# A change to a kernel

A Trainium2 kernel in Tile. Each change is traced through the code before it is run; then its result is given, and at the end why.

## The inputs

From the reference program:

~~~python
D_MODEL = 1024
BATCH = 1
SEQ = 2048
DEPTH = 1
CHUNK = 64
GROUP_W = 512
N_GROUPS = 3
D_MIX = N_GROUPS * GROUP_W
H_A = 4
DH_A = GROUP_W // H_A
CONV_K = 4
POOL_WINDOWS = (2, 4, 8, 16)
N_POOL = len(POOL_WINDOWS)
DC_B = GROUP_W // N_POOL
H_C = 4
DH_C = GROUP_W // H_C
N_MEM = 256
EPS = 1e-6
_SIZES = (2 * GROUP_W, GROUP_W, GROUP_W, GROUP_W, 2 * H_A, GROUP_W, GROUP_W, GROUP_W, GROUP_W)
N_IN = sum(_SIZES)
_OFFS = tuple(int(v) for v in np.cumsum(_SIZES)[:-1])
kernel_name = "hybrid_mlstm_pool_memattn_block"
_drawn_inputs = setup_inputs
def setup_inputs(seed: int = 0) -> dict:
    key = jax.random.key(seed)
    ks = jax.random.split(key, 16)
    nrm = jax.random.normal
    f32 = jnp.float32
    x = nrm(ks[0], (BATCH, SEQ, D_MODEL), f32)
    mem = nrm(ks[1], (BATCH, N_MEM, D_MODEL), f32)
    norm_g = 1.0 + 0.1 * nrm(ks[2], (DEPTH, D_MODEL), f32)
    w_in = nrm(ks[3], (DEPTH, D_MODEL, N_IN), f32) * D_MODEL ** -0.5
    b_i = 0.1 * nrm(ks[4], (DEPTH, H_A), f32)
    b_f = jnp.linspace(3.0, 6.0, H_A, dtype=f32)[None, :] + 0.1 * nrm(ks[5], (DEPTH, H_A), f32)
    b_gates = jnp.concatenate([b_i, b_f], axis=-1)
    conv_w = nrm(ks[6], (DEPTH, CONV_K, 2 * GROUP_W), f32) * CONV_K ** -0.5
    conv_b = 0.02 * nrm(ks[7], (DEPTH, 2 * GROUP_W), f32)
    mlstm_norm_g = 1.0 + 0.1 * nrm(ks[8], (DEPTH, GROUP_W), f32)
    pool_w = nrm(ks[9], (DEPTH, N_POOL, DC_B, DC_B), f32) * DC_B ** -0.5
    pool_scale = 1.0 + 0.1 * nrm(ks[10], (DEPTH, GROUP_W), f32)
    mem_norm_g = 1.0 + 0.1 * nrm(ks[11], (DEPTH, D_MODEL), f32)
    w_mem_kv = nrm(ks[12], (DEPTH, D_MODEL, 2 * GROUP_W), f32) * D_MODEL ** -0.5
    w_out = nrm(ks[13], (DEPTH, D_MIX, D_MODEL), f32) * D_MIX ** -0.5
    final_norm_g = 1.0 + 0.1 * nrm(ks[14], (D_MODEL,), f32)
    return {"x": x, "mem": mem, "norm_g": norm_g, "w_in": w_in, "b_gates": b_gates,
            "conv_w": conv_w, "conv_b": conv_b, "mlstm_norm_g": mlstm_norm_g,
            "pool_w": pool_w, "pool_scale": pool_scale, "mem_norm_g": mem_norm_g,
            "w_mem_kv": w_mem_kv, "w_out": w_out, "final_norm_g": final_norm_g}
def setup_inputs(seed=0):
    import zlib
    import numpy as np
    out = dict(_drawn_inputs(seed))
    spreads = {}
    factors = {'conv_b': 24.902, 'mem_norm_g': 8.0, 'mlstm_norm_g': 4.166, 'pool_scale': 4.37}
    for name, (base, spread) in spreads.items():
        noise = np.random.default_rng([zlib.crc32(name.encode()), seed]).standard_normal(out[name].shape)
        drawn = base * np.exp(spread * noise) if base else spread * noise
        out[name] = __import__('jax').numpy.asarray(drawn.astype(out[name].dtype))
    for name, factor in factors.items():
        out[name] = (out[name] * factor).astype(out[name].dtype)
    return out
~~~

## The kernel

This version passes the check below. Parts that the changes do not touch are left out, as marked.

~~~python
import math
from contextlib import ExitStack
import numpy as np
import concourse.bacc as bacc
import concourse.bass as bass
import concourse.tile as tile
from concourse import mybir
from concourse.bass_utils import run_bass_kernel_spmd
from concourse.masks import make_identity
F32 = mybir.dt.float32
F32R = mybir.dt.float32r
AF = mybir.ActivationFunctionType
ALU = mybir.AluOpType
AX = mybir.AxisListType
P = 128
SEQ = 2048
D = 1024
KD = D // P
NB = 4
BW = SEQ // NB
NT = SEQ // P
H = 4
GW = 512
NMEM = 256
MT = NMEM // P
KO = 3 * GW // P
WINS = (2, 4, 8, 16)
EPS = 1e-6
TOKW = (256, 256, 256, 256, 256, 264)
BIG = 1e30
SC = 1.0 / math.sqrt(P)
C_NG, C_MG, C_CW, C_CB, C_OG, C_RAT, NCOL = 0, 8, 16, 48, 56, 64, 128
def hybrid_block(tc, xT, xn, memT, wch, wtok, wtokg, wkm, wvm, wo, pw, cols, bg, gf, out):
    nc = tc.nc
    V, A, G, T = nc.vector, nc.scalar, nc.gpsimd, nc.tensor
    dma = nc.sync.dma_start
    NC_ = NT * H
    def r32(t):
        return t.bitcast(F32)
    now = [0]
    due = []
    def later(n, fn):
        due.append((now[0] + n, fn))
    def tick():
        now[0] += 1
        ready = [f for t, f in due if t <= now[0]]
        due[:] = [(t, f) for t, f in due if t > now[0]]
        for f in ready:
            f()
    def flush():
        while due:
            tick()
    def pool(name, bufs=1, side="left"):
        cm = tc.tile_pool(name=name, bufs=bufs, side=side, reuse_waits="tile")
        return cm, cm.__enter__()
    def close(cm):
        cm.__exit__(None, None, None)
    with ExitStack() as outer:
        cp = outer.enter_context(tc.tile_pool(name="cp", bufs=1))
        dp = outer.enter_context(tc.tile_pool(name="dp", bufs=1, space=bass.MemoryType.DRAM))
        ps = outer.enter_context(tc.tile_pool(name="ps", bufs=2, space=bass.MemoryType.PSUM))
# ... lines 62 to 68 stand in the diff
        mask = const([P, P], "mask")
        mhalf = const([P, 4], "mhalf")
        bgb = const([P, 8], "bgb")
        rt = const([P, NT], "rt")
        rm = const([P, MT], "rm")
        gat = const([P, NT, 8], "gat")
        tcols = const([P, 3, NC_], "tcols")
        decay = const([P, NC_], "decay")
        halo = const([P, 8, 4], "halo")
        d_qk = [dp.tile([P, 4, 8, P], F32, name=f"d_qk{b}", tag=f"d_qk{b}") for b in range(NB)]
        d_y = [dp.tile([P, 4, 8, P], F32, name=f"d_y{b}", tag=f"d_y{b}") for b in range(NB)]
# ... lines 80 to 86 stand in the diff
        make_identity(nc, ident)
        G.memset(mask, 0.0)
# ... lines 89 to 116 stand in the diff
            T.matmul(po, al, bh, start=False, stop=last)
        def rsqrt_mean(dst, src, w, n):
            ms = small([P, 16], "ms")
            V.tensor_scalar(ms[:, :w], src, 1.0 / n, EPS, ALU.mult, ALU.add)
            G.tensor_tensor(dst, ms[:, :w], mhalf[:, :w], ALU.pow)
        def sum_rows(acc, w):
            pr = bank([P, 4], "aux")
            for i in range(w):
                T.matmul(pr[:, i:i + 1], acc[:, i * P:(i + 1) * P], ones[:, 0:1], start=True, stop=True)
            return pr
        def diag(src_cols, w):
            dg = misc([P, 4, P], "dg")
            for i in range(w):
                V.tensor_scalar(dg[:, i], ident, src_cols[:, i:i + 1], None, ALU.mult)
            return dg
        def bcast_rows(dst, dg, w):
            pb = bank([P, 4, P], "aux")
            T.matmul(pb[:, :w], ones, dg[:, :w], start=True, stop=True)
            A.activation(dst, pb[:, :w].rearrange("p a b -> p (a b)"), AF.Copy)
        wshape = [P, KD, P]
# ... lines 137 to 143 stand in the diff
                proj_k(pp, W, b, k)
                if k == 3:
                    tick()
# ... lines 147 to 193 stand in the diff
                if k == 2 and prev is not None:
# ... lines 195 to 217 stand in the diff
        vml = kp.tile([P, MT, GW], F32R, name="vml", tag="k3")
        dma(bgb, bg.partition_broadcast(P))
        def tev(name, w=256):
            return misc([P, w], name, tag="tev", bufs=2)
        mh, ml = [], []
        pvm = [bank([P, GW], "pt") for _ in range(MT)]
        def mem_load():
            macc = tev("macc")
            for i in range(4):
                mh.append(misc([P, 2, NMEM], f"mh{i}", F32R))
                ml.append(misc([P, 2, NMEM], f"ml{i}", F32R))
                raw = misc([P, 2, NMEM], "mraw")
                dma(raw, memT[2 * i:2 * i + 2].rearrange("k p m -> p k m"))
                for q in range(2):
                    k = 2 * i + q
                    g = col[:, C_MG + k:C_MG + k + 1]
                    A.activation(mh[i][:, q], raw[:, q], AF.Copy, scale=g)
                    V.scalar_tensor_tensor(ml[i][:, q], raw[:, q], g, r32(mh[i][:, q]), ALU.mult, ALU.subtract)
                    if k == 0:
                        V.tensor_tensor(macc, raw[:, q], raw[:, q], ALU.mult)
                    else:
                        V.tensor_tensor(raw[:, q], raw[:, q], raw[:, q], ALU.mult)
                        V.tensor_tensor(macc, macc, raw[:, q], ALU.add)
            def norm():
                rsqrt_mean(rm, sum_rows(macc, MT)[:, :MT], MT, D)
                dg = diag(rm, MT)
                later(2, lambda: bcast_rows(rmb, dg, MT))
            later(1, norm)
        def mem_k(h):
            W = load_w(wkm[h], wshape, V)
            def go():
                pp = bank([P, NMEM], "aux")
# ... lines 250 to 256 left out
        def mem_v(q):
            W = load_w(wvm[q], [P, 2, GW], V)
            def go():
                for i in range(MT):
                    for kk in range(2):
                        k = 2 * q + kk
                        sl = slice(i * P, (i + 1) * P)
# ... lines 264 to 271 left out
        def gate_stats():
# ... lines 273 to 294 left out
            def s1():
                for dst, t in ((igT, igc), (lfT, lf)):
                    pt = bank([NC_, P], "aux")
# ... lines 298 to 302 left out
            def s2():
                pt = bank([1, 2, NC_], "aux")
                T.matmul(pt[:, 0], bT[:, P - 1:P], ident[:NC_, :NC_], start=True, stop=True)
                T.matmul(pt[:, 1], cm[:, P - 1:P], ident[:NC_, :NC_], start=True, stop=True)
                V.tensor_copy(rows[:, 0:2], pt)
                V.tensor_tensor(gm, gm, bL, ALU.add)
                V.memset(mp_[:, 0:H], 0.0)
                for h in range(H):
                    s = lambda r: r.rearrange("p (c h) -> p h c", h=H)[:, h]
                    V.tensor_tensor_scan(s(mn), s(bL), s(gm), 0.0, ALU.add, ALU.max)
                V.tensor_copy(mp_[:, H:], mn[:, :NC_ - H])
                V.tensor_tensor(dc, bL, mp_, ALU.add)
                V.tensor_tensor(dc, dc, mn, ALU.subtract)
            def s3():
                pt = bank([P, NC_], "aux")
                T.matmul(pt, ones[0:1], dc, start=True, stop=True)
                A.activation(decay, pt, AF.Exp)
                pt = bank([NC_, 1], "aux")
                T.matmul(pt, mp_, ones[0:1, 0:1], start=True, stop=True)
                V.tensor_copy(mpc[:NC_], pt)
                V.tensor_scalar(Am, cm, mpc[:NC_], None, ALU.max)
                A.activation(Em, Am, AF.Exp, scale=-1.0, bias=mpc[:NC_])
                V.tensor_scalar(nal[:NC_], Am[:, P - 1:P], -1.0, None, ALU.mult)
                A.activation(wT, aT, AF.Exp, bias=nal[:NC_])
                V.tensor_tensor(fl, Am, bT, ALU.add)
                A.activation(fl, fl, AF.Exp, scale=-1.0)
                V.tensor_scalar(fl, fl, math.sqrt(P), None, ALU.mult)
                dma(d_a, Am)
                dma(d_e, Em)
            def s4():
                pt = bank([P, 3, NC_], "aux")
                for i, t in enumerate((aT, wT, fl)):
                    T.transpose(pt[:, i], t, ident[:NC_, :NC_])
# ... lines 336 to 379 stand in the diff
                zs.append(z)
                tick()
            return zs
        def emit_y(slot, b, pp, z):
# ... lines 384 to 424 stand in the diff
            qh = misc([P, BW], "qh", F32R)
            ql = misc([P, BW], "ql", F32R)
            A.activation(qh, q, AF.Copy)
            V.tensor_tensor(ql, q, r32(qh), ALU.subtract)
            pes, pts, tt = [], [], []
            def scores(half):
                pS = bank([P, 2, NMEM], "aux")
                for i in range(2):
                    sl = slice((2 * half + i) * P, (2 * half + i + 1) * P)
                    mm3(pS[:, i], qh[:, sl], ql[:, sl], kmh[:, h], kml[:, h], True, True)
                nm = small([P, 2], "nmx")
                V.tensor_reduce(nm, pS, AX.X, ALU.max)
                V.tensor_scalar(nm, nm, -SC, None, ALU.mult)
                pe = misc([P, 2, NMEM], "pe")
                sm = small([P, 2], "smx")
                for i in range(2):
                    A.activation(pe[:, i], pS[:, i], AF.Exp, scale=SC, bias=nm[:, i:i + 1], accum_out=sm[:, i:i + 1])
                V.reciprocal(sm, sm)
                for i in range(2):
                    V.tensor_scalar(pe[:, i], pe[:, i], sm[:, i:i + 1], None, ALU.mult)
                pes.append(pe)
            def transposes(half):
                if half == 0:
                    pts.extend(bank([P, BW], "pt") for _ in range(MT))
                for m in range(MT):
                    for i in range(2):
                        o = (2 * half + i) * P
                        T.transpose(pts[m][:, o:o + P], pes[half][:, i, m * P:(m + 1) * P], ident)
                if half == 1:
                    for m in range(MT):
                        th = misc([P, BW], "th", F32R)
                        tl = misc([P, BW], "tl", F32R)
                        A.activation(th, pts[m], AF.Copy)
# ... lines 458 to 464 stand in the diff
                emit_y(4 + h, b, po, z)
            later(1, lambda: scores(0))
            later(2, lambda: scores(1))
# ... lines 468 to 537 stand in the diff
            dma(qk, d_qk[b][:, cc])
            Ab = st([P, H, P], "Ab")
            dma(Ab, d_a[hs].partition_broadcast(P))
# ... lines 541 to 546 stand in the diff
            dma(gz.rearrange("p a h d -> p (a h d)"), d_tok[c][:, GW:3 * GW])
            loaded[c] = qk, Ab, Eb, vt, gz
        def cell(c):
            qk, Ab, Eb, vt, gz = loaded.pop(c)
            hs = slice(c * H, (c + 1) * H)
            G.tensor_tensor(Ab, Ab, mask.unsqueeze(1).to_broadcast([P, H, P]), ALU.add)
            Dm = st([P, H, P], "Dm")
            for h in range(H):
                A.activation(Dm[:, h], Ab[:, h], AF.Exp, scale=-1.0, bias=aS[:, c * H + h:c * H + h + 1])
# ... lines 556 to 562 stand in the diff
                pS = bank([P, H, P], "aux")
                for h in range(H):
                    T.matmul(pS[:, h], qk[:, H + h], qk[:, h], start=True, stop=True)
                V.tensor_tensor(Dm, pS, Dm, ALU.mult)
            def s_kt():
                pK = bank([P, H, P], "aux")
                for h in range(H):
                    T.transpose(pK[:, h], qk[:, H + h], ident)
                V.tensor_tensor(kw, pK, wS[:, hs].unsqueeze(2).to_broadcast([P, H, P]), ALU.mult)
            def s_num(half):
                pN.append(bank([P, 2, 256], "pt"))
                for i in range(2):
                    h = 2 * half + i
                    if c > 0:
                        T.matmul(pN[half][:, i, 0:P + 1], Eb[:, h], Co[:, h], start=True, stop=False)
                    T.matmul(pN[half][:, i, 0:P + 1], Dm[:, h], vt[:, h], start=c == 0, stop=True)
            def s_kv(half):
                pC = bank([P, 2, 256], "aux")
                for i in range(2):
                    T.matmul(pC[:, i, 0:P + 1], kw[:, 2 * half + i], vt[:, 2 * half + i], start=True, stop=True)
                for i in range(2):
                    h = 2 * half + i
                    if c == 0:
                        V.tensor_copy(Cw[:, h], pC[:, i, 0:P + 1])
                    else:
                        V.scalar_tensor_tensor(Cw[:, h], Co[:, h], decay[:, c * H + h:c * H + h + 1],
                                               pC[:, i, 0:P + 1], ALU.mult, ALU.add)
            def s_h():
                rec = st([P, H], "rec")
# ... lines 592 to 599 left out
                sq = st([P, P], "sq")
                for h in range(H):
                    V.scalar_tensor_tensor(hh[:, h], pN[h // 2][:, h % 2, 0:P], rec[:, h:h + 1], gz[:, 0, h], ALU.mult, ALU.mult)
                    A.activation(sq, hh[:, h], AF.Square, accum_out=ss[:, h:h + 1])
                V.tensor_scalar(ss, ss, 1.0 / P, EPS, ALU.mult, ALU.add)
                G.tensor_tensor(ss, ss, mhalf[:, 0:H], ALU.pow)
                for h in range(H):
                    V.scalar_tensor_tensor(hh[:, h], hh[:, h], ss[:, h:h + 1], gz[:, 1, h], ALU.mult, ALU.mult)
            def s_y():
                pY = bank([P, H, P], "aux")
                for h in range(H):
                    T.transpose(pY[:, h], hh[:, h], ident)
                yh = st([P, H, P], "yah", F32R)
                yl = st([P, H, P], "yal", F32R)
                A.activation(yh, pY, AF.Copy)
                V.tensor_tensor(yl, pY, r32(yh), ALU.subtract)
                yas[c] = yh, yl
            later(1, s_scores)
            if c < NT - 1:
                later(2, s_kt)
            def nums():
                s_num(0)
                s_num(1)
                s_h()
            later(3, nums)
            if c < NT - 1:
                later(4, lambda: s_kv(0))
                later(5, lambda: s_kv(1))
            later(13, s_y)
# ... lines 629 to 657 stand in the diff
                    tick()
                for i in range(8, KO):
                    out_k(c, i, yas[c])
                    tick()
            else:
                flush()
                for n in range(2):
                    for i in range(8, KO):
# ... lines 666 to 672 stand in the diff
    win, wkv, wout = f("w_in")[0], f("w_mem_kv")[0], f("w_out")[0]
    cc = np.ascontiguousarray
    def chtile(w, c0):
        return w[:, c0:c0 + P].reshape(KD, P, P).transpose(1, 0, 2).reshape(P, D)
    chs = [j * P for j in range(8)] + [o + j * P for o in (2568, 3080, 3592, 4104) for j in range(4)]
    wch = np.stack([chtile(win, c) for c in chs]).reshape(24, P, KD, P)
    def moving(w, nk):
        kk = w.shape[0] // P // nk
        return w.reshape(kk, nk, P, w.shape[1]).transpose(0, 2, 1, 3).reshape(kk, P, nk * w.shape[1])
    wtok = np.stack([moving(win[:, 1024 + 256 * n:1280 + 256 * n], 4) for n in range(5)])
    wtokg = moving(win[:, 2304:2568], 4)
    wkm = np.stack([chtile(wkv, h * P) for h in range(H)]).reshape(H, P, KD, P)
    wvm = moving(wkv[:, GW:], 2).reshape(4, P, 2, GW)
    tr = lambda v, n: v.reshape(n, P).T
    ratio = np.array([[w / min(t + 1, w) for t in range(16)] for w in WINS], x.dtype).reshape(1, 64)
    cols = np.concatenate([
        tr(f("norm_g")[0], KD), tr(f("mem_norm_g")[0], KD),
        f("conv_w")[0].reshape(4, 8, P).transpose(2, 1, 0).reshape(P, 32), tr(f("conv_b")[0], 8),
        tr(f("mlstm_norm_g")[0], 4), tr(f("pool_scale")[0], 4), np.broadcast_to(ratio, (P, 64))], axis=1)
    pw = f("pool_w")[0].transpose(1, 0, 2)
    return {
        "xT": cc(x.T.reshape(KD, P, SEQ)), "xn": cc(x), "memT": cc(mem.T.reshape(KD, P, NMEM)),
        "wch": cc(wch), "wtok": cc(wtok), "wtokg": cc(wtokg), "wkm": cc(wkm), "wvm": cc(wvm),
        "wo": cc(wout.reshape(KO, P, D)), "pw": cc(pw), "cols": cc(cols),
        "bg": cc(f("b_gates")[0]), "gf": cc(f("final_norm_g")),
    }
def kernel(**inputs):
    arrays = {f"in_{n}_dram": a for n, a in _layout(inputs).items()}
# ... lines 701 to 707 stand in the diff
~~~

## The check

Each version is built for the chip and then run in the instruction-level simulator with its race detector on. The run must end, and the outputs must be finite and agree with the reference within bounds. A version can fail by a data race, a semaphore race, a deadlock, NaN or inf, wrong values, a read of memory that it has not written, or a refusal by the build. The simulator fills memory that was never written with NaN and refuses most reads of bytes that still belong to an earlier tile. Tile gives a tile its slot at its first write; tiles of one tag take their slots in the order in which the code first writes them, while other ready work may be reordered; a deadlock over slots is found when the kernel is built.

## Change 1, to the kernel above

~~~diff
--- before.py
+++ after.py
@@ -62,7 +62,7 @@
         def const(shape, name, dtype=F32):
             return cp.tile(shape, dtype, name=name, tag=name)
         def bank(shape, tag):
-            return ps.tile(list(shape), F32, name=tag, tag=tag, bufs=4 if tag == "mm" else 2)
+            return ps.tile(list(shape), F32, name=tag, tag=tag, bufs={"mm": 3, "pv": 1}.get(tag, 2))
         col = const([P, NCOL], "col")
         ident = const([P, P], "ident")
         ones = const([P, P], "ones")
@@ -80,7 +80,6 @@
         d_tok = [dp.tile([P, 3 * GW], F32, name=f"d_t{t}", tag=f"d_t{t}") for t in range(NT)]
         d_a = dp.tile([NC_, P], F32, name="d_a", tag="d_a")
         d_e = dp.tile([NC_, P], F32, name="d_e", tag="d_e")
-        dma(col, cols)
         V.memset(ones, 1.0)
         V.memset(mhalf, -0.5)
         V.memset(halo, 0.0)
@@ -89,28 +88,35 @@
         G.affine_select(out=mask, in_=mask, compare_op=ALU.is_ge, fill=BIG, base=0,
                         pattern=[[1, P]], channel_multiplier=-1)
         xcm, xp = pool("xp", side="right")
-        xh = [xp.tile([P, SEQ], F32R, name=f"xh{k}", tag=f"xh{k}") for k in range(KD)]
-        xl = [xp.tile([P, SEQ], F32R, name=f"xl{k}", tag=f"xl{k}") for k in range(KD)]
+        xs = [[xp.tile([P, 2, BW], F32R, name=f"x{b}_{k}", tag=f"x{b * KD + k}") for k in range(KD)] for b in range(NB)]
         bcm, bp = pool("bp")
         rbc = bp.tile([P, SEQ], F32, name="rbc", tag="rbc")
         rmb = bp.tile([P, NMEM], F32, name="rmb", tag="rmb")
         pwh = bp.tile([P, 4, P], F32R, name="pwh", tag="pwh")
         pwl = bp.tile([P, 4, P], F32R, name="pwl", tag="pwl")
         pools = {}
-        def misc(shape, name, dtype=F32, tag="m", bufs=None):
+        TAGS = {
+            "xr": ("xr", 4), "sq": ("sq", 2), "dg": ("dg", 1), "text": ("text", 2), "cacc": ("cacc", 2),
+            "mraw": ("mraw", 1),
+            "q": ("q", 1), "qh": ("qh", 2), "ql": ("ql", 2), "pe": ("pe", 4), "th": ("th", 2), "tl": ("tl", 2), "y": ("y", 2),
+            "p": ("q", 1), "phi": ("qh", 2), "plo": ("ql", 2), "usum": ("pe", 4), "uext": ("th", 2), "pwr": ("y", 2),
+        }
+        def misc(shape, name, dtype=F32, tag=None, bufs=None):
+            if tag is None:
+                tag, bufs = TAGS.get(name.rstrip("0123456789"), ("m", None))
             return pools["m"].tile(shape, dtype, name=name, tag=tag, bufs=bufs)
         def small(shape, name):
             return pools["m"].tile(shape, F32, name=name, tag="s" + "_".join(map(str, shape)), bufs=4)
-        def split(raw, shape, lo_eng, name="w"):
-            hi = pools["w"].tile(shape, F32R, name="whi", tag="whi")
-            lo = pools["w"].tile(shape, F32R, name="wlo", tag="wlo")
+        def split(raw, shape, lo_eng, wp):
+            hi = wp.tile(shape, F32R, name="whi", tag="whi")
+            lo = wp.tile(shape, F32R, name="wlo", tag="wlo")
             A.activation(hi, raw, AF.Copy)
             lo_eng.tensor_tensor(lo, raw, r32(hi), ALU.subtract)
             return hi, lo
-        def load_w(src, shape, lo_eng):
-            raw = pools["w"].tile(shape, F32, name="wraw", tag="wraw", bufs=1)
+        def load_w(src, shape, lo_eng, wp=None):
+            raw = wb.tile(shape, F32, name="wraw", tag="wraw", bufs=1)
             dma(raw, src)
-            return split(raw, shape, lo_eng)
+            return split(raw, shape, lo_eng, wp or wb)
         def mm3(po, ah, al, bh, bl, first, last):
             T.matmul(po, ah, bh, start=first, stop=False)
             T.matmul(po, ah, bl, start=False, stop=False)
@@ -137,7 +143,7 @@
         def blk(b):
             return slice(b * BW, (b + 1) * BW)
         def proj_k(pp, W, b, k):
-            mm3(pp, W[0][:, k], W[1][:, k], xh[k][:, blk(b)], xl[k][:, blk(b)], k == 0, k == KD - 1)
+            mm3(pp, W[0][:, k], W[1][:, k], xs[b][k][:, 0], xs[b][k][:, 1], k == 0, k == KD - 1)
         def proj(W, b):
             pp = bank([P, BW], "mm")
             for k in range(KD):
@@ -147,47 +153,67 @@
             return pp
         def evac_qk(j, b, pp):
             t = misc([P, BW + 4], "text")
-            V.tensor_copy(t[:, 0:3], halo[:, j, 0:3])
+            G.tensor_copy(t[:, 0:3], halo[:, j, 0:3])
             V.tensor_tensor(t[:, 3:BW + 3], pp, rbc[:, blk(b)], ALU.mult)
-            V.tensor_copy(halo[:, j, 0:3], t[:, BW:BW + 3])
+            G.tensor_copy(halo[:, j, 0:3], t[:, BW:BW + 3])
             w = lambda i: col[:, C_CW + 4 * j + i:C_CW + 4 * j + i + 1]
             c = misc([P, BW], "cacc")
-            V.tensor_scalar(c, t[:, 3:BW + 3], w(3), col[:, C_CB + j:C_CB + j + 1], ALU.mult, ALU.add)
+            if j < NG0:
+                V.tensor_scalar(c, t[:, 3:BW + 3], w(3), col[:, C_CB + j:C_CB + j + 1], ALU.mult, ALU.add)
+            else:
+                A.activation(c, t[:, 3:BW + 3], AF.Identity, scale=w(3), bias=col[:, C_CB + j:C_CB + j + 1])
             for i in (2, 1, 0):
                 V.scalar_tensor_tensor(c, t[:, i:i + BW], w(i), c, ALU.mult, ALU.add)
             A.activation(c, c, AF.Silu)
-            dma(d_qk[b][:, :, j, :], c.rearrange("p (a b) -> p a b", a=4))
+            nc.scalar.dma_start(d_qk[b][:, :, j, :], c.rearrange("p (a b) -> p a b", a=4))
         kcm, kp = pool("kp")
-        wcm, pools["w"] = pool("wa", 4)
+        wcm, wb = pool("wb", 2)
+        acm, wa = pool("wa", 2)
         mcm, pools["m"] = pool("m0", 12)
         NG0 = 3
         def load_x(b, k, acc):
             xr = misc([P, BW], "xr")
             dma(xr, xT[k, :, blk(b)])
             g = col[:, C_NG + k:C_NG + k + 1]
-            A.activation(xh[k][:, blk(b)], xr, AF.Copy, scale=g)
-            V.scalar_tensor_tensor(xl[k][:, blk(b)], xr, g, r32(xh[k][:, blk(b)]), ALU.mult, ALU.subtract)
+            xt = xs[b][k]
+            A.activation(xt[:, 0], xr, AF.Copy, scale=g)
+            V.scalar_tensor_tensor(xt[:, 1], xr, g, r32(xt[:, 0]), ALU.mult, ALU.subtract)
             if k == 0:
                 A.activation(acc, xr, AF.Square)
             else:
                 sq = misc([P, BW], "sq")
-                A.activation(sq, xr, AF.Square)
+                if k % 4 == 3:
+                    V.tensor_tensor(sq, xr, xr, ALU.mult)
+                else:
+                    A.activation(sq, xr, AF.Square)
                 G.tensor_tensor(acc, acc, sq, ALU.add)
         w0 = []
-        accs = {0: misc([P, BW], "acc")}
+        for j in range(NG0):
+            wp = wb if j < 2 else wa
+            raw = kp.tile(wshape, F32, name=f"w0raw{j}", tag=f"k{j}")
+            hi = wp.tile(wshape, F32R, name="whi", tag="whi")
+            lo = wp.tile(wshape, F32R, name="wlo", tag="wlo")
+            w0.append((hi, lo, raw))
+        def prep_w0(j, half):
+            hi, lo, raw = w0[j]
+            sl = slice(4 * half, 4 * half + 4)
+            dma(raw[:, sl], wch[j, :, sl])
+            A.activation(hi[:, sl], raw[:, sl], AF.Copy)
+            V.tensor_tensor(lo[:, sl], raw[:, sl], r32(hi[:, sl]), ALU.subtract)
+        acc2 = kp.tile([P, 2, BW], F32, name="acc2", tag="k3")
+        accs = [acc2[:, b % 2] for b in range(NB)]
+        prep_w0(0, 0)
+        dma(col, cols)
         for k in range(KD):
-            if k < NG0:
-                raw = kp.tile(wshape, F32, name=f"w0raw{k}", tag=f"k{k}")
-                dma(raw, wch[k])
-                w0.append(split(raw, wshape, V))
             load_x(0, k, accs[0])
+            if k < 5:
+                prep_w0(*((1, 0), (2, 0), (0, 1), (1, 1), (2, 1))[k])
         prev = None
         for b in range(NB):
-            if b + 1 < NB:
-                accs[b + 1] = misc([P, BW], "acc")
+            if b == 0:
                 for k in range(KD):
-                    load_x(b + 1, k, accs[b + 1])
-            pps = [bank([P, BW], "mm"), bank([P, BW], "pt" if b % 2 else "mm"), bank([P, BW], "pt" if b % 2 else "mm")]
+                    load_x(1, k, accs[1])
+            pps = [bank([P, BW], t) for t in (("pt", "pt", "pv") if b % 2 else ("mm", "mm", "mm"))]
             for k in range(KD):
                 for W, pp in zip(w0, pps):
                     proj_k(pp, W, b, k)
@@ -195,23 +221,36 @@
                     bcast_rows(rbc[:, blk(b - 1)], prev[0], 4)
                     for j, pp in enumerate(prev[1]):
                         evac_qk(j, b - 1, pp)
+                        if b + 1 < NB:
+                            for kk in ((0, 1, 2), (3, 4, 5), (6, 7))[j]:
+                                load_x(b + 1, kk, accs[b + 1])
             pr = sum_rows(accs[b], 4)
             rsqrt_mean(rt[:, 4 * b:4 * b + 4], pr, 4, D)
             prev = diag(rt[:, 4 * b:4 * b + 4], 4), pps
-        W = load_w(wch[NG0], wshape, G)
+            if b == 1:
+                nextW = load_w(wch[NG0], wshape, G, wa)
+        W = nextW
         for b in range(NB):
             pp = proj(W, b)
+            if b == 1:
+                nextW = load_w(wch[NG0 + 1], wshape, G)
             if b == 0:
                 bcast_rows(rbc[:, blk(NB - 1)], prev[0], 4)
                 for j, qq in enumerate(prev[1]):
                     evac_qk(j, NB - 1, qq)
             evac_qk(NG0, b, pp)
+        def load_tok(n, wp):
+            w = TOKW[n]
+            src = wtokg if w == 264 else wtok[n]
+            return [load_w(src[q].rearrange("p (k w) -> p k w", k=4), [P, 4, w], (G, V)[q], wp) for q in range(2)]
         for j in range(NG0 + 1, 8):
-            W = load_w(wch[j], wshape, G)
+            W = nextW
             for b in range(NB):
                 evac_qk(j, b, proj(W, b))
+                if b == 1:
+                    nextW = load_w(wch[j + 1], wshape, G, wb if j < 5 else wa) if j < 7 else load_tok(0, wb)
         close(mcm)
-        mcm, pools["m"] = pool("m1", 10)
+        mcm, pools["m"] = pool("m1", 8)
         kmh = kp.tile([P, H, NMEM], F32R, name="kmh", tag="k0")
         kml = kp.tile([P, H, NMEM], F32R, name="kml", tag="k1")
         vmh = kp.tile([P, MT, GW], F32R, name="vmh", tag="k2")
@@ -336,44 +375,55 @@
                 V.tensor_copy(tcols, pt)
             for i, f in enumerate((s1, s2, s3, s4)):
                 later(3 * i + 3, f)
-        for n in (0, 5, 1, 2, 3, 4):
+        order = (0, 5, 1, 2, 3, 4)
+        for idx, n in enumerate(order):
             w = TOKW[n]
-            src = wtokg if w == 264 else wtok[n]
-            Ws = [load_w(src[q].rearrange("p (k w) -> p k w", k=4), [P, 4, w], (G, V)[q]) for q in range(2)]
-            if n == 0:
-                mem_load()
+            Ws = nextW
             for t in range(NT):
                 pp = bank([P, w], "mm")
-                sl = slice(t * P, (t + 1) * P)
+                sl = slice(t % 4 * P, (t % 4 + 1) * P)
                 for k in range(KD):
                     W = Ws[k // 4]
-                    mm3(pp, xh[k][:, sl], xl[k][:, sl], W[0][:, k % 4], W[1][:, k % 4], k == 0, k == KD - 1)
+                    xt = xs[t // 4][k]
+                    mm3(pp, xt[:, 0, sl], xt[:, 1, sl], W[0][:, k % 4], W[1][:, k % 4], k == 0, k == KD - 1)
                 ev = tev("tev")
                 A.activation(ev, pp[:, :256], (AF.Copy, AF.Sigmoid, AF.Silu)[n // 2], scale=rt[:, t:t + 1])
-                dma(d_tok[t][:, n * 256:(n + 1) * 256], ev)
+                nc.scalar.dma_start(d_tok[t][:, n * 256:(n + 1) * 256], ev)
                 if w == 264:
                     V.scalar_tensor_tensor(gat[:, t], pp[:, 256:264], rt[:, t:t + 1], bgb, ALU.mult, ALU.add)
                 tick()
-                if n == 0 and 2 <= t < 10:
+                if idx == 0 and t == 4:
+                    mem_load()
+                if idx == 1 and 2 <= t < 10:
                     if t % 2 == 0:
                         mem_k(t // 2 - 1)
                     else:
                         mem_v(t // 2 - 1)
+                if t == 12:
+                    nextW = load_tok(order[idx + 1], (wa, wb)[idx % 2]) if idx < 5 else load_w(wch[20], wshape, G)
             if w == 264:
                 gate_stats()
         flush()
         close(mcm)
-        close(wcm)
+        close(acm)
         mcm, pools["m"] = pool("m2", 15)
-        wcm, pools["w"] = pool("wb", 2)
+        wseq = [wch[i + h] for h in range(4) for i in (20, 16)] + [wch[i + g] for g in (3, 2, 1, 0) for i in (12, 8)]
+        wseq = iter(wseq[1:])
+        wnext = [nextW]
+        def prefetch():
+            src = next(wseq, None)
+            wnext.append(load_w(src, wshape, G) if src is not None else None)
         pwr = misc([P, 4, P], "pwr")
         dma(pwr, pw)
         A.activation(pwh, pwr, AF.Copy)
         V.tensor_tensor(pwl, pwr, r32(pwh), ALU.subtract)
-        def gate(W, nm):
+        def gate(nm):
             zs = []
+            W = wnext.pop(0)
             for b in range(NB):
                 pp = proj(W, b)
+                if b == 1:
+                    prefetch()
                 z = misc([P, BW], nm, tag="z", bufs=5)
                 V.tensor_tensor(z, pp, rbc[:, blk(b)], ALU.mult)
                 A.activation(z, z, AF.Silu)
@@ -384,41 +434,34 @@
             y = misc([P, BW], "y")
             V.tensor_tensor(y, pp, z, ALU.mult)
             dma(d_y[b][:, :, slot, :], y.rearrange("p (a b) -> p a b", a=4))
-        HL = 15
-        uhalo = const([P, 16], "uhalo")
-        for g, win in enumerate(WINS):
-            zs = gate(load_w(wch[12 + g], wshape, G), "zb")
-            W = load_w(wch[8 + g], wshape, G)
-            for b in range(NB):
-                pp = proj(W, b)
-                u = misc([P, BW + 16], "uext")
-                if b == 0:
-                    G.memset(u[:, 0:HL], 0.0)
-                else:
-                    G.tensor_copy(u[:, 0:HL], uhalo[:, 0:HL])
-                V.tensor_tensor(u[:, HL:HL + BW], pp, rbc[:, blk(b)], ALU.mult)
-                if b + 1 < NB:
-                    G.tensor_copy(uhalo[:, 0:HL], u[:, BW:BW + HL])
-                src, step = u, 1
-                while step < win:
-                    s = misc([P, BW + 16], "usum")
-                    o = HL - (win - 2 * step)
-                    G.tensor_tensor(s[:, o:HL + BW], src[:, o:HL + BW], src[:, o - step:HL + BW - step], ALU.add)
-                    src, step = s, 2 * step
-                if b == 0:
-                    V.tensor_tensor(src[:, HL:HL + 16], src[:, HL:HL + 16], col[:, C_RAT + 16 * g:C_RAT + 16 * g + 16], ALU.mult)
-                p = misc([P, BW], "p")
-                V.scalar_tensor_tensor(p, src[:, HL:HL + BW], 1.0 / win, u[:, HL:HL + BW], ALU.mult, ALU.subtract)
-                phi = misc([P, BW], "phi", F32R)
-                plo = misc([P, BW], "plo", F32R)
-                A.activation(phi, p, AF.Copy)
-                V.tensor_tensor(plo, p, r32(phi), ALU.subtract)
-                def pool_mm(g=g, b=b, phi=phi, plo=plo, z=zs[b]):
-                    py = bank([P, BW], "aux")
-                    mm3(py, pwh[:, g], pwl[:, g], phi, plo, True, True)
-                    emit_y(g, b, py, z)
-                later(4, pool_mm)
-                tick()
+        korder = [8, 7, 9, 6, 10, 5, 11, 4, 0, 1, 2, 3]
+        woh, wol = {}, {}
+        def prep_wo(i):
+            k = korder[i]
+            if i < 8:
+                raw = wb.tile([P, D], F32, name="woraw", tag=("wraw", "whi", "wlo")[i % 3], bufs=1 if i % 3 == 0 else 2)
+            else:
+                raw = xp.tile([P, D], F32, name="woraw", tag=f"x{22 + i % 2}")
+            dma(raw, wo[k])
+            slot = 2 * i if i < 8 else 2 * i + 8
+            woh[k] = xp.tile([P, D], F32R, name=f"woh{k}", tag=f"x{slot}")
+            wol[k] = xp.tile([P, D], F32R, name=f"wol{k}", tag=f"x{slot + 1}")
+            if k >= 8:
+                A.activation(woh[k], raw, AF.Copy)
+                G.tensor_tensor(wol[k], raw, r32(woh[k]), ALU.subtract)
+            else:
+                g = col[:, C_OG + k:C_OG + k + 1]
+                A.activation(woh[k], raw, AF.Copy, scale=g)
+                V.scalar_tensor_tensor(wol[k], raw, g, r32(woh[k]), ALU.mult, ALU.subtract)
+        def load_y(c):
+            b, cc = divmod(c, 4)
+            yr = xp.tile([P, 8, P], F32, name="yr", tag="x16")
+            dma(yr, d_y[b][:, cc])
+            yh = xp.tile([P, 8, P], F32R, name="ybh", tag=f"x{17 + c % 2}")
+            yl = xp.tile([P, 8, P], F32R, name="ybl", tag=f"x{19 + c % 2}")
+            A.activation(yh, yr, AF.Copy)
+            G.tensor_tensor(yl, yr, r32(yh), ALU.subtract)
+            return yh, yl
         def attend(h, b, pp, z):
             q = misc([P, BW], "q")
             V.tensor_tensor(q, pp, rbc[:, blk(b)], ALU.mult)
@@ -458,7 +501,7 @@
                         V.tensor_tensor(tl, pts[m], r32(th), ALU.subtract)
                         tt.append((th, tl))
             def pv():
-                po = bank([P, BW], "mm")
+                po = bank([P, BW], "pv")
                 sl = slice(h * P, (h + 1) * P)
                 for m in range(MT):
                     mm3(po, vmh[:, m, sl], vml[:, m, sl], tt[m][0], tt[m][1], m == 0, m == MT - 1)
@@ -468,70 +511,91 @@
             later(3, lambda: transposes(0))
             later(4, lambda: transposes(1))
             later(5, pv)
+        ybs = {}
         for h in range(H):
-            zs = gate(load_w(wch[20 + h], wshape, G), "zc")
-            W = load_w(wch[16 + h], wshape, G)
+            zs = gate("zc")
+            W = wnext.pop(0)
             for b in range(NB):
                 attend(h, b, proj(W, b), zs[b])
-                if (h, b) != (H - 1, NB - 1):
-                    tick()
-        close(xcm)
-        ocm, op = pool("op", side="right")
-        woh = [op.tile([P, D], F32R, name=f"woh{k}", tag=f"woh{k}") for k in range(KO)]
-        wol = [op.tile([P, D], F32R, name=f"wol{k}", tag=f"wol{k}") for k in range(KO)]
-        gfb = op.tile([P, D], F32, name="gfb", tag="gfb")
-        korder = [8, 4, 9, 5, 10, 6, 11, 7, 0, 1, 2, 3]
-        def prep_wo(i):
-            k = korder[i]
-            raw = pools["w"].tile([P, D], F32, name="woraw", tag=("wraw", "whi", "wlo")[i % 3], bufs=1 if i % 3 == 0 else 2)
-            dma(raw, wo[k])
-            if k >= 8:
-                A.activation(woh[k], raw, AF.Copy)
-                G.tensor_tensor(wol[k], raw, r32(woh[k]), ALU.subtract)
-            else:
-                g = col[:, C_OG + k:C_OG + k + 1]
-                A.activation(woh[k], raw, AF.Copy, scale=g)
-                V.scalar_tensor_tensor(wol[k], raw, g, r32(woh[k]), ALU.mult, ALU.subtract)
-        def load_y(c):
-            b, cc = divmod(c, 4)
-            yr = op.tile([P, 8, P], F32, name="yr", tag="yr")
-            dma(yr, d_y[b][:, cc])
-            yh = op.tile([P, 8, P], F32R, name="ybh", tag="ybh", bufs=2)
-            yl = op.tile([P, 8, P], F32R, name="ybl", tag="ybl", bufs=2)
-            A.activation(yh, yr, AF.Copy)
-            G.tensor_tensor(yl, yr, r32(yh), ALU.subtract)
-            return yh, yl
+                if b == 1:
+                    prefetch()
+                tick()
         outs = {}
         def out_k(c, i, ys, cols_=(0, 1)):
             k = korder[i]
             yh, yl = (t[:, k - 4] if k >= 4 else t[:, k] for t in ys)
-            for p_, (l, w) in enumerate(((yh, woh[k]), (yh, wol[k]), (yl, woh[k]))):
-                for n in cols_:
-                    T.matmul(outs[c][n], l, w[:, n * 512:(n + 1) * 512], start=i == 0 and p_ == 0, stop=i == KO - 1 and p_ == 2)
-        ybs = {0: load_y(0)}
-        for i in range(KO):
-            prep_wo(i)
+            ops = ((yh, woh[k]), (yh, wol[k]), (yl, woh[k]))
+            seq = [(p_, n) for p_ in range(3) for n in cols_]
+            if i == 0:
+                seq.sort(key=lambda t: t[1])
+            for p_, n in seq:
+                l, w = ops[p_]
+                T.matmul(outs[c][n], l, w[:, n * 512:(n + 1) * 512], start=i == 0 and p_ == 0, stop=i == KO - 1 and p_ == 2)
+        HL = 15
+        uhalo = const([P, 16], "uhalo")
+        for g in (3, 2, 1, 0):
+            win = WINS[g]
+            zs = gate("zb")
+            W = wnext.pop(0)
+            for b in range(NB):
+                pp = proj(W, b)
+                if b == 1:
+                    prefetch()
+                u = misc([P, BW + 16], "uext")
+                if b == 0:
+                    G.memset(u[:, 0:HL], 0.0)
+                else:
+                    G.tensor_copy(u[:, 0:HL], uhalo[:, 0:HL])
+                V.tensor_tensor(u[:, HL:HL + BW], pp, rbc[:, blk(b)], ALU.mult)
+                if b + 1 < NB:
+                    G.tensor_copy(uhalo[:, 0:HL], u[:, BW:BW + HL])
+                src, step = u, 1
+                while step < win:
+                    s = misc([P, BW + 16], "usum")
+                    o = HL - (win - 2 * step)
+                    (G if step in (1, 4) else V).tensor_tensor(
+                        s[:, o:HL + BW], src[:, o:HL + BW], src[:, o - step:HL + BW - step], ALU.add)
+                    src, step = s, 2 * step
+                if b == 0:
+                    V.tensor_tensor(src[:, HL:HL + 16], src[:, HL:HL + 16], col[:, C_RAT + 16 * g:C_RAT + 16 * g + 16], ALU.mult)
+                p = misc([P, BW], "p")
+                V.scalar_tensor_tensor(p, src[:, HL:HL + BW], 1.0 / win, u[:, HL:HL + BW], ALU.mult, ALU.subtract)
+                phi = misc([P, BW], "phi", F32R)
+                plo = misc([P, BW], "plo", F32R)
+                A.activation(phi, p, AF.Copy)
+                V.tensor_tensor(plo, p, r32(phi), ALU.subtract)
+                def pool_mm(g=g, b=b, phi=phi, plo=plo, z=zs[b]):
+                    py = bank([P, BW], "pv")
+                    mm3(py, pwh[:, g], pwl[:, g], phi, plo, True, True)
+                    emit_y(g, b, py, z)
+                later(4, pool_mm)
+                if g == 0 and b < 2:
+                    for i in range(4 * b, 4 * b + 4):
+                        prep_wo(i)
+                if g == 0 and b == 2:
+                    ybs[0] = load_y(0)
+                if (g, b) != (0, NB - 1):
+                    tick()
+        ybs[1] = load_y(1)
+        gfb = xp.tile([P, D], F32, name="gfb", tag="x21")
         dma(gfb, gf.partition_broadcast(P))
         outs[0] = [bank([P, 512], "mm") for _ in range(2)]
         for i in range(8):
             out_k(0, i, ybs[0])
             tick()
         flush()
+        close(mcm)
         close(wcm)
-        close(mcm)
         close(kcm)
         close(bcm)
+        for i in range(8, KO):
+            prep_wo(i)
         scm, sp = pool("sp", 2)
-        NV = 3
-        vts = [sp.tile([P, H, P + 1], F32, name=f"vt{i}", tag=f"vt{i}", bufs=1) for i in range(NV)]
-        for t in vts:
-            G.memset(t[:, :, P:P + 1], 1.0)
-        Cn = [sp.tile([P, H, P + 1], F32, name=f"Cn{i}", tag=f"Cn{i}", bufs=1) for i in range(2)]
         aS, wS, fS = (tcols[:, i] for i in range(3))
         def st(shape, name, dtype=F32):
             return sp.tile(shape, dtype, name=name, tag=name)
         loaded, yas = {}, {}
-        def load_chunk(c):
+        def load_chunk(c, dma=nc.sync.dma_start):
             b, cc = divmod(c, 4)
             hs = slice(c * H, (c + 1) * H)
             qk = st([P, 8, P], "qk")
@@ -541,6 +605,9 @@
             Eb = st([P, H, P], "Eb")
             if c > 0:
                 dma(Eb, d_e[hs].partition_broadcast(P))
+            if c < NV:
+                vts.append(sp.tile([P, H, P + 1], F32, name=f"vt{c}", tag=f"vt{c}", bufs=1))
+                G.memset(vts[c][:, :, P:P + 1], 1.0)
             vt = vts[c % NV]
             dma(vt[:, :, 0:P], d_tok[c][:, 0:GW].rearrange("p (h d) -> p h d", h=H))
             gz = st([P, 2, H, P], "gz")
@@ -556,7 +623,7 @@
             if c > 0:
                 G.tensor_tensor(Eb, qk[:, 0:H], Eb, ALU.mult)
             Co, Cw = Cn[(c + 1) % 2], Cn[c % 2]
-            kw = st([P, H, P], "kw")
+            kw = sp.tile([P, H, P], F32, name="kw", tag="kw")
             hh = st([P, H, P], "hh")
             pN = []
             def s_scores():
@@ -629,29 +696,43 @@
         def finish(c, xr):
             xo = st([P, D], "xo")
             fs = st([P, 4], "fs")
+            last = c == NT - 1
+            if last:
+                xg = st([P, D], "qk")
             for n in range(2):
                 sl = slice(n * 512, (n + 1) * 512)
                 V.tensor_tensor(xo[:, sl], outs[c][n], xr[:, sl], ALU.add)
-                A.activation(xr[:, sl], xo[:, sl], AF.Square, accum_out=fs[:, n:n + 1])
-            V.tensor_tensor(fs[:, 2:3], fs[:, 0:1], fs[:, 1:2], ALU.add)
-            V.tensor_scalar(fs[:, 2:3], fs[:, 2:3], 1.0 / D, EPS, ALU.mult, ALU.add)
+                A.activation(xr[:, sl], xo[:, sl], AF.Square, scale=1.0 / math.sqrt(D), accum_out=fs[:, n:n + 1])
+                if last:
+                    V.tensor_tensor(xg[:, sl], xo[:, sl], gfb[:, sl], ALU.mult)
+            V.tensor_scalar(fs[:, 2:3], fs[:, 0:1], fs[:, 1:2], EPS, ALU.add, ALU.add)
             G.tensor_tensor(fs[:, 3:4], fs[:, 2:3], mhalf[:, 0:1], ALU.pow)
-            V.scalar_tensor_tensor(xo, xo, fs[:, 3:4], gfb, ALU.mult, ALU.mult)
-            dma(out[c * P:(c + 1) * P], xo)
+            if last:
+                for n in range(2):
+                    sl = slice(n * 512, (n + 1) * 512)
+                    V.tensor_scalar(xo[:, sl], xg[:, sl], fs[:, 3:4], None, ALU.mult)
+                    dma(out[c * P:(c + 1) * P, sl], xo[:, sl])
+            else:
+                V.scalar_tensor_tensor(xo, xo, fs[:, 3:4], gfb, ALU.mult, ALU.mult)
+                dma(out[c * P:(c + 1) * P], xo)
+        NV = 3
+        vts = []
         load_chunk(0)
         load_chunk(1)
+        Cn = [sp.tile([P, H, P + 1], F32, name=f"Cn{i}", tag=f"Cn{i}", bufs=1) for i in range(2)]
         cell(0)
         for c in range(NT):
             xr = st([P, D], "xr")
             dma(xr, xn[c * P:(c + 1) * P])
             if c + 1 < NT:
-                ybs[c + 1] = load_y(c + 1)
-                outs[c + 1] = [bank([P, 512], "mm") for _ in range(2)]
+                outs[c + 1] = [bank([P, 512], "pv" if n and c % 2 == 0 else "mm") for n in range(2)]
                 for i in range(8):
-                    if i == 4:
+                    if i == 0:
                         cell(c + 1)
                     out_k(c + 1, i, ybs[c + 1])
                     tick()
+                    if i == 1 and c + 2 < NT:
+                        ybs[c + 2] = load_y(c + 2)
                     if i == 5 and c + 2 < NT:
                         load_chunk(c + 2)
                 while c not in yas:
@@ -666,7 +747,7 @@
                         out_k(c, i, yas[c], (n,))
             finish(c, xr)
         close(scm)
-        close(ocm)
+        close(xcm)
 def _layout(inp):
     f = lambda n: np.asarray(inp[n])
     x, mem = f("x")[0], f("mem")[0]
@@ -701,7 +782,7 @@
     nc = bacc.Bacc("TRN2", target_bir_lowering=False, num_devices=1, dynamic_dma_scratch_size=1024)
     args = [nc.dram_tensor(n, a.shape, mybir.dt.from_np(a.dtype), kind="ExternalInput").ap() for n, a in arrays.items()]
     out = nc.dram_tensor("out_0_dram", (SEQ, D), F32, kind="ExternalOutput").ap()
-    with tile.TileContext(nc) as tc:
+    with tile.TileContext(nc, schedule_with_timeline_sim=True) as tc:
         hybrid_block(tc, *args, out)
     r = run_bass_kernel_spmd(nc, [arrays], core_ids=[0])
     return r.results[0]["out_0_dram"].reshape(1, SEQ, D)
~~~

### Trace

1. Hunks in order.
- `bank`: tag `mm` goes from 4 to 3 slots; new tag `pv` has 1; `aux` and `pt` keep 2.
- `dma(col, cols)` moves behind `prep_w0(0, 0)`.
- `xh`/`xl` become 32 tiles `x0..x31` of [P,2,512], one per (block, k). `misc` gets per-name tags; `split`/`load_w` take a pool.
- `evac_qk`: halo copies on Pool, an ACT affine for `j >= 3`, store on the ACT queue. Pool `wa(4)` becomes `wb(2)` plus `wa(2)`.
- The x loads and `w0` halves interleave; weights are prefetched through `nextW`. `m1` drops from 10 to 8 slots.
- Token loop: `mem_load` at idx 0, t 4; `mem_k`/`mem_v` at idx 1.
- Attention now runs before the pools, with `WINS` in order 3,2,1,0. `prep_wo`, `load_y` and `gfb` reuse the `x` tags; `pool_mm` and the attention `pv` use bank `pv`.
- Tail: `vts` are made lazily, `cell(c + 1)` moves from `i == 4` to `i == 0`, `load_y` runs two ahead, `finish` is split for the last chunk.
- The TileContext gets a timeline option.

2. PSUM banks: 3 + 1 + 2 + 2 = 8. The Trainium skill gives eight 2 KiB banks per partition, so all are used. First phase: even b takes three `mm`, odd b takes `pt`, `pt`, `pv`; the evacuation of b-1 sits at k == 2 of b, so b = 2 finds b = 0's banks freed. Tail: outs[0] = mm,mm; outs[1] = mm,pv; outs[2] = mm,mm. Two adjacent chunks hold three `mm` and one `pv`, which fits exactly.

3. SBUF, bytes per partition, first phase. `xp` 131072; `kp` 16384; `wb` 5 × 4224 = 21120 (the [P,4,264] tile sets the size); `wa` 4 × 4224 = 16896; `bp` 13312; `cp` about 3936; `m0` 8192 + 4096 + 2048 + 4160 + 4096 + 256 = 22848. Total 225568. The skill gives 224 KiB active, and the kernel asks for 1024 bytes of DMA scratch, leaving 228352. In `m2`: 2048 + 4096 + 4096 + 8448 + 4224 + 4096 + 4096 + 10240 + 128 = 41472 replaces `wa` and `m1`, giving about 227300. It fits with roughly 1 KB over.

4. Weight slots. `w0` uses two `wb` slots and one of `wa`; `wch[3]` takes the other `wa` slot. `wch[4]` and `wch[5]` go to `wb`, `wch[6]` and `wch[7]` to `wa`, `load_tok(0)` to `wb`, then the token groups alternate. `mem_k`/`mem_v` use `wb` at idx 1, when group 0 is finished and the next refill is only at t 12. No user overlaps its replacement. `wseq` holds 16 sources, one already loaded, and the 16 `pop(0)` calls match.

5. Do `gate_stats` tiles fit in 8 `m` slots? Its allocation lines are left out, so nothing is inferred. `mh` and `ml` take exactly 8, and `mraw` and `dg` have tags of their own.

6. Shared tags and deferred readers. `proj` ticks at k == 3 and each gate, attention and pool loop body ticks once, except that of the last pool block, so any other block is two ticks. An attention block issued at time 0 runs its scores at 1 and 2, transposes at 3 and 4, `pv` at 5. `qh` is done before the next block; `th` is written at 4, read at 5, and rewritten at 6. For `phi` with 2 slots: pool block 0 is issued at 0, its `pool_mm` falls at 4, inside `proj` of block 2, before `phi` of block 2 is written. The last attention block finishes within the first pool gate's ticks, before `uext` takes `th`.

7. Does `ybs[0] = load_y(0)` at `g == 0, b == 2` read slot 0 of `d_y[0]` too soon? `pool_mm` for (0, 0) was due four ticks on: after b 0, in proj 1, after b 1, in proj 2. It is therefore emitted before the body of b 2. The read follows its writer.

8. Reuse of `x` tags. `prep_wo(0..3)` write x0..x7 after proj of block 0, `prep_wo(4..7)` write x8..x15 after block 1, `load_y(0)` writes x16, x17, x19 after block 2, and the final four use x24..x31 with raws x22 and x23 after block 3. Each overwrite comes after the last projection reading that block. `ybs[c + 2]` reuses the parity of `ybs[c]`, whose eight `out_k` calls lie one trip earlier.

9. Tail, first trip, with the moved cell. `flush()` has emptied `due`; take now = 0. `cell(0)` queues `s_scores` at 1, `s_kt` at 2, `nums` at 3, `s_kv(0)` at 4, `s_kv(1)` at 5. Then c = 0: `xr`, its DMA, two banks, and at i = 0 `if i == 0: cell(c + 1)`. No `tick()` stands between. `cell(1)` therefore queues the same stages at 1, 2, 3, 4, 5.

10. Does `cell(1)` need anything from `cell(0)`? `Co, Cw = Cn[(c + 1) % 2], Cn[c % 2]`: for c = 0, Cw = Cn[0]; for c = 1, Co = Cn[0]. At tick 3, `nums` of cell 0 and then of cell 1 run. The latter meets `if c > 0: T.matmul(pN[half][:, i, 0:P + 1], Eb[:, h], Co[:, h], start=True, stop=False)`, which reads Cn[0] for all four heads. The only writer of Cn[0] so far is `V.tensor_copy(Cw[:, h], pC[:, i, 0:P + 1])` in `s_kv` of cell 0, emitted at ticks 4 and 5. No memset of `Cn` is printed; it is made just before `cell(0)`.

11. Could dependency tracking reorder the pair? It follows the order in which the code issues accesses: the matmul precedes the first write, so the write waits for the read rather than the reverse. Formerly `cell(1)` came at i == 4, after four ticks, so its `nums` fell at 7, after the state writes at 4 and 5. Middle trip: `cell(8)` starts at i = 0 of c = 7, at least twelve ticks after `cell(7)`, so its state is written. Only chunk 1 is broken, but on every schedule.

12. Other tail places. `xg` takes a `qk` slot of equal size whose chunk is finished. `fs[:, 2:3]` adds two fp32 pointer scalars, and the skill requires only a shared dtype. The `vts` ones column is set before each first use.

13. Weighing: the bank, space and tag questions close on counts. The certain fault is the read of Cn[0] by chunk 1's numerator before any write. The expected failure is a read of never-written memory; a NaN downstream would be its consequence, and a refusal at build of a tile read before its first write is the nearest alternative.

Verdict before the run: it reads memory that it has not written, or goes out of bounds (chance of passing: 4 in 100).

### Result

The version read memory that it had not written, or went out of bounds.

~~~text
RuntimeError: Attempt to read data for sbuf tensor Cn0_8199 (id: 884) accessed memory that's potentially conflicting with
  - vml_1676 (line 257, 
~~~

## Trying a fix

Steps 9 to 11 found it: Cn0_8199 (id: 884) is the never-written Cn[0] read by chunk 1's numerator. Its bytes once held vml_1676 (line 257), from the closed kp pool; the message is cut there. Only the first trip needs the later start.

~~~diff
--- before.py
+++ after.py
@@ -728,5 +728,5 @@
                 outs[c + 1] = [bank([P, 512], "pv" if n and c % 2 == 0 else "mm") for n in range(2)]
                 for i in range(8):
-                    if i == 0:
+                    if i == (4 if c == 0 else 0):
                         cell(c + 1)
                     out_k(c + 1, i, ybs[c + 1])
~~~

With the start at i == 4, cell(1)'s nums fall at tick 7, after both state writes at 4 and 5. load_chunk(2) still follows at i == 5, and cell(2) starts at tick 17, after cell(1)'s writes at 8 and 9. No tile or bank is added. The build got through slot allocation, but the tail beyond this read has not been seen to run, so a hidden race or wrong value there is the remaining risk. Chance of passing: 87 in 100.

The patched version passed the check.

The run confirms the forecast: with `cell(1)` started at `i == 4` of the first trip the whole check passes, so no hidden race or wrong value showed in the tail. The patched version was not run on a chip. The patch cures the fault and gives up the earlier start for chunk 1 alone, while later chunks keep `i == 0`. The change's other hunks passed together; none was tested alone.

## Why change 1 failed

Deferred stages run in the order that `later` and `tick` give them, and a reader issued before the first writer of a tile has no write to wait for. The four ticks of `out_k` before `i == 4` had kept chunk 1 behind chunk 0's state.

By the code a chip would be harmed as well: the matmul would use leftover bytes as chunk 1's state (not run).

The trace in hindsight. The trace's forecast was right, and steps 9 to 11 decided it. Step 12 is false in "adds two fp32 pointer scalars": `V.tensor_scalar(fs[:, 2:3], fs[:, 0:1], fs[:, 1:2], EPS, ALU.add, ALU.add)` has one, `fs[:, 1:2]`; `EPS` is an immediate. Step 3 is false in "`wb` 5 × 4224 = 21120": `load_tok(order[idx + 1], (wa, wb)[idx % 2])` puts the 264-wide `whi` and `wlo` in `wa` at idx 0, and only their `wraw` in `wb`. So `wb` takes 4224 + 4 × 4096 = 20608 bytes, and the totals are about 225056 and 226784, not 225568 and about 227300. Against a limit of about 228,200, both totals still fit. Step 13's nearest alternative, a refusal at build, is ruled out, since the error is a read in the run. The same fact settles the space of step 3 and the slot doubt of step 5, which rested on left-out `gate_stats` lines, as far as building goes; the patched version, which adds no tile, then passed.

To carry over. When a call that queues deferred stages is moved earlier, or the ticks before it are taken away, recompute the tick of each stage on the first trip and check that the carried state is written before the next stage reads it.
